# A change to a kernel

A Trainium2 kernel in Tile. Each change is traced through the code before it is run; then its result is given, and at the end why.

## The inputs

From the reference program:

~~~python
D_MODEL = 2048
BATCH = 1
SEQ = 256
DEPTH = 1
CTX_LEN = 256
GRID_W = 64
MLA_HEADS = 8
MLA_Q_RANK = 512
MLA_KV_RANK = 512
MLA_NOPE = 128
MLA_ROPE = 64
MLA_V = 128
MLA_QK = MLA_NOPE + MLA_ROPE
ROPE_BASE = 10000.0
Q_BLOCK = 128
DN_HEADS = 8
DN_DK = 128
DN_DV = 128
DN_CONV = 3
DN_CHUNK = 64
FFN_HIDDEN = 5504
FFN_CONV = 3
EPS = 1e-6
IN_SPLITS = (MLA_Q_RANK, MLA_KV_RANK, MLA_ROPE,
             DN_HEADS * DN_DK, DN_HEADS * DN_DK, DN_HEADS * DN_DV, DN_HEADS * DN_DV,
             2 * DN_HEADS, 2 * DN_HEADS, D_MODEL, D_MODEL)
IN_WIDTH = sum(IN_SPLITS)
kernel_name = 'hybrid_mla_gdn_convglu_dit'
_drawn_inputs = setup_inputs
def setup_inputs(seed: int = 0) -> dict:
    key = jax.random.key(seed)
    ks = jax.random.split(key, 32)
    L, D, H = DEPTH, D_MODEL, DN_HEADS
    f32 = jnp.float32
    def nrm(i, shape, scale):
        return jax.random.normal(ks[i], shape, f32) * scale
    def gain(i, n):
        return 1.0 + 0.01 * jax.random.normal(ks[i], (L, n), f32)
    dt = jnp.exp(jax.random.uniform(ks[20], (L, 2, H), f32, math.log(1e-3), math.log(1e-1)))
    dt_bias = dt + jnp.log(-jnp.expm1(-dt))
    a_log = jnp.log(jax.random.uniform(ks[21], (L, 2, H), f32, 1.0, 16.0))
    return {
        'x': nrm(0, (BATCH, SEQ, D), 1.0),
        'c': nrm(1, (BATCH, D), 1.0),
        'ctx': nrm(2, (BATCH, CTX_LEN, D), 1.0),
        'c_ctx': nrm(3, (D,), 1.0),
        'w_ada': nrm(4, (L, D, 6 * D), 0.5 * D ** -0.5),
        'b_ada': nrm(5, (L, 6 * D), 0.01),
        'norm_mix': gain(6, D),
        'w_in': nrm(7, (L, D, IN_WIDTH), D ** -0.5),
        'q_a_norm': gain(8, MLA_Q_RANK),
        'w_q_b': nrm(9, (L, MLA_Q_RANK, MLA_HEADS * MLA_QK), MLA_Q_RANK ** -0.5),
        'kv_a_norm': gain(10, MLA_KV_RANK),
        'w_kv_b': nrm(11, (L, MLA_KV_RANK, MLA_HEADS * (MLA_NOPE + MLA_V)), MLA_KV_RANK ** -0.5),
        'q_norm': gain(12, MLA_QK),
        'k_norm': gain(13, MLA_QK),
        'w_o_mla': nrm(14, (L, MLA_HEADS * MLA_V, D), (MLA_HEADS * MLA_V) ** -0.5),
        'dn_conv': nrm(15, (L, DN_CONV, DN_HEADS * (2 * DN_DK + DN_DV)), DN_CONV ** -0.5),
        'dn_a_log': a_log,
        'dn_dt_bias': dt_bias,
        'dn_o_norm': gain(16, DN_DV),
        'w_o_dn': nrm(17, (L, DN_HEADS * DN_DV, D), (DN_HEADS * DN_DV) ** -0.5),
        'w_out': nrm(18, (L, D, D), D ** -0.5),
        'norm_ffn': gain(19, D),
        'w_ffn_up': nrm(22, (L, D, 2 * FFN_HIDDEN), D ** -0.5),
        'ffn_conv': nrm(23, (L, FFN_CONV, FFN_HIDDEN), FFN_CONV ** -0.5),
        'w_ffn_down': nrm(24, (L, FFN_HIDDEN, D), FFN_HIDDEN ** -0.5),
    }
def setup_inputs(seed=0):
    import zlib
    import numpy as np
    out = dict(_drawn_inputs(seed))
    spreads = {}
    factors = {'ctx': 3.594,
     'b_ada': 5.844,
     'norm_mix': 8.0,
     'q_a_norm': 29.332,
     'w_q_b': 4.249,
     'kv_a_norm': 30.094,
     'q_norm': 24.539,
     'k_norm': 28.008,
     'dn_a_log': 2.811,
     'dn_o_norm': 33.951,
     'norm_ffn': 37.729}
    for name, (base, spread) in spreads.items():
        noise = np.random.default_rng([zlib.crc32(name.encode()), seed]).standard_normal(out[name].shape)
        drawn = base * np.exp(spread * noise) if base else spread * noise
        out[name] = jnp.asarray(drawn.astype(out[name].dtype))
    for name, factor in factors.items():
        out[name] = (out[name] * factor).astype(out[name].dtype)
    return out
~~~

## The kernel

This version passes the check below. Parts that the changes do not touch are left out, as marked.

~~~python
from contextlib import ExitStack
import concourse.bass as bass
import concourse.tile as tile
from concourse import mybir
from concourse.masks import make_identity
from concourse._compat import with_exitstack
F32 = mybir.dt.float32
F32R = mybir.dt.float32r
AF = mybir.ActivationFunctionType
ALU = mybir.AluOpType
AX = mybir.AxisListType
PSUM = bass.MemoryType.PSUM
DRAM = bass.MemoryType.DRAM
P = 128
D = 2048
KD = D // P
T = 256
HEADS = 8
FF = 5504
NFF = FF // P
EPS = 1e-6
NEG = -1.0e9
N1 = 3
G3 = 96 + 256 * N1
GR = 1024
GH = 512
NR = 5
NH = 6
AD = 0.55
GD0 = 2
SC = 7500
ON = 3000
CA = 3000
# ... lines 34 to 46 stand in the diff
SCALE = 192.0 ** -0.5
@with_exitstack
def hybrid_block(ctx: ExitStack, tc: tile.TileContext, io, dbg=None):
    nc = tc.nc
    act, dve, pool, sync = nc.scalar, nc.vector, nc.gpsimd, nc.sync
    class Ordered:
        def __init__(self, engine):
            self.engine, self.pinned = engine, False
        def __getattr__(self, name):
            f = getattr(self.engine, name)
            def issue(*a, **k):
                i = f(*a, **k)
                if self.pinned:
                    tc.keep_in_program_order(i)
# ... lines 61 to 67 stand in the diff
    ad = ctx.enter_context(pool_("ad", 1))
    hp = ctx.enter_context(pool_("hp", 1))
    wr = ctx.enter_context(pool_("wr", 2))
    psm = ctx.enter_context(tc.tile_pool(name="psm", bufs=4, space=PSUM))
    psa = ctx.enter_context(tc.tile_pool(name="psa", bufs=4, space=PSUM))
    dram = ctx.enter_context(tc.tile_pool(name="dram", bufs=1, space=DRAM))
    def dump(name, ap):
        if dbg is not None and name in dbg:
            sync.dma_start(dbg[name], ap)
    ident = const.tile([P, P], F32, name="ident")
    make_identity(nc, ident)
    ones = const.tile([P, 1], F32, name="ones")
    dve.memset(ones, 1.0)
    onesr = const.tile([P, P], F32R, name="onesr")
# ... lines 82 to 96 stand in the diff
        act.copy(hi, raw)
        dve.tensor_tensor(out=lo, in0=raw, in1=hi, op=ALU.subtract)
    def raw_w(src):
        n = src.shape[1]
        raw = wr.tile([P, GR], F32, tag="raw", name="raw", bufs=NR)[:, :n]
        sync.dma_start(raw, src)
        return raw
    def load_w(src):
        g = []
        for o in range(0, src.shape[1], GR):
            raw = raw_w(src[:, o : min(o + GR, src.shape[1])])
            for i in range(0, raw.shape[1], GH):
                n = min(GH, raw.shape[1] - i)
                hi = wp.tile([P, GH], F32R, tag="whi", name="whi", bufs=NH)[:, :n]
                lo = wp.tile([P, GH], F32R, tag="wlo", name="wlo", bufs=NH)[:, :n]
                split(raw[:, i : i + n], hi, lo)
                g.append((hi, lo))
        return lambda o, m=P: tuple(w[:, o % GH : o % GH + m] for w in g[o // GH])
    def lazy_w(src):
        cur = [None, None]
        def W(o, m=P):
            if cur[0] != o // GR:
                cur[:] = o // GR, load_w(src[:, o // GR * GR : min(o // GR * GR + GR, src.shape[1])])
            return cur[1](o % GR, m)
        return W
    def mm_hl(ps, M, w, x, first, last):
        hi, lo = w
        xf = x.rearrange("p a b -> p (a b)")
        if last and not first:
            pe.matmul(ps[:M, :T], lo, x[:, 0, :], start=False, stop=False)
            pe.matmul(ps[:M, :], hi, xf, start=False, stop=True)
        else:
            pe.matmul(ps[:M, :], hi, xf, start=first, stop=False)
            pe.matmul(ps[:M, :T], lo, x[:, 0, :], start=False, stop=last)
    def col_sum(out, x, w, start=True, stop=True):
        for j in range(4):
            js = slice(32 * j, 32 * j + 32)
            pe.matmul(out[js], x[:, js], w, start=start, stop=stop)
    def rsq(pl, out, in_, n):
        pool.tensor_tensor(out=out, in0=in_, in1=half.broadcast_to([P, n]), op=ALU.pow)
    def row_diag(pl, r, n):
        rh = pl.tile([P, n], F32R, tag="rb_h", name="rb_h")
        rl = pl.tile([P, n], F32, tag="rb_l", name="rb_l")
        dve.tensor_copy(rh, r)
        dve.tensor_tensor(out=rl, in0=r, in1=rh, op=ALU.subtract)
        idb = ident.unsqueeze(1).broadcast_to([P, n, P])
        dgs = []
        for v in (rh, rl):
            dg = pl.tile([P, n, P], F32R, tag="rb_d", name="rb_d", bufs=2)
            dve.tensor_tensor(out=dg, in0=idb, in1=v.unsqueeze(2).broadcast_to([P, n, P]), op=ALU.mult)
            dgs.append(dg)
        return dgs
    def row_spread(ps, dgs, n):
        for k, dg in enumerate(dgs):
            pe.matmul(ps[:, : n * P], onesr, dg.rearrange("p a b -> p (a b)"), start=k == 0, stop=k == 1)
    def row_bcast(pl, ps, r, n):
        row_spread(ps, row_diag(pl, r, n), n)
    class Rms:
        def __init__(self, pl, K, ns):
            self.pl, self.K, self.n, self.k = pl, K, 2 * ns, 0
            self.ss = psa.tile([P, 4], F32, tag="aux", name="ss")
        def add(self, *xs):
            sq = self.pl.tile([P, 2, T], F32, tag="sq", name="sq")
            for s, x in enumerate(xs):
                act.activation(sq[:, s], x, AF.Square)
            self.add_sq(sq)
        def add_sq(self, sq):
            sqf = sq.rearrange("p a b -> p (a b)")
            for t in range(self.n):
                col_sum(self.ss[:, t : t + 1], sqf[:, t * P : (t + 1) * P], ones[:, 0:1], self.k == 0 and t == 0, self.k == self.K - 1 and t == self.n - 1)
            self.k += 1
        def finish(self, mul, out):
            n, pl = self.n, self.pl
            ms = pl.tile([P, 4], F32, tag="ms", name="ms", bufs=1)[:, :n]
            dve.tensor_scalar(out=ms, in0=self.ss[:, :n], scalar1=mul, scalar2=EPS, op0=ALU.mult, op1=ALU.add)
            rsq(pl, ms, ms, n)
            bc_ps = psa.tile([P, 512], F32, tag="aux", name="bc_ps")
            for t in range(n):
                pe.matmul(bc_ps[:, t * P : t * P + P], ms[:, t : t + 1].broadcast_to([P, P]), ident, start=True, stop=True)
            if out is not None:
                act.copy(out.rearrange("p a b -> p (a b)"), bc_ps[:, : n * P])
            return bc_ps
    def rms_bcast(pl, K, src, mul, out):
        r = Rms(pl, K, len(src(0)))
        for k in range(K):
            r.add(*src(k))
        r.finish(mul, out)
    class Side:
        def __init__(self, gen):
            self.gen, self.owed = gen, 0
        def __call__(self, ns):
            self.owed += ns
            while self.gen is not None and self.owed > 0:
                cost = next(self.gen, None)
                if cost is None:
                    self.gen = None
                else:
                    self.owed -= cost
        def finish(self):
            self(1 << 60)
    adaT = const.tile([P, 64], F32, name="adaT")
    def ada_rest():
        def load(i):
            w = wr.tile([P, GR], F32, tag="raw", name="rawa", bufs=NR)
            c, n = divmod(i, 32)
            sync.dma_start(w, io["wada2"][c, (n // 16 + c) % 2, n % 16])
            return w
        parts = ad.tile([P, 2, 16], F32, name="parts")
        half, ahead = None, load(0)
        for i in range(128):
# ... lines 207 to 214 stand in the diff
            dve.tensor_tensor_reduce(out=w, in0=w, in1=sch, scale=1.0, scalar=0.0, op0=ALU.mult, op1=ALU.add, accum_out=parts[:, h, j : j + 1])
            if n == 31:
                cs = slice(16 * c, 16 * c + 16)
                dve.tensor_tensor(out=adaT[:, cs], in0=parts[:, 0], in1=parts[:, 1], op=ALU.add)
                dve.tensor_tensor(out=adaT[:, cs], in0=adaT[:, cs], in1=bada[:, 32 + 16 * c : 48 + 16 * c], op=ALU.add)
                ada.done = c + 1
# ... lines 221 to 227 stand in the diff
    pa = pA.enter_context(pool_("pa", 1))
    pA2 = ctx.enter_context(ExitStack())
    pa2 = pA2.enter_context(pool_("pa2", 2))
    scb = pa.tile([P, 2, D], F32, name="scb")
    shs = pa.tile([P, KD, 2], F32, name="shs")
# ... lines 233 to 239 stand in the diff
    sc = const.tile([P, KD, 2], F32, name="sc")
    dve.scalar_tensor_tensor(out=sc, in0=th, scalar=1.0, in1=cv, op0=ALU.add, op1=ALU.mult)
    dve.tensor_scalar(out=sc, in0=sc, scalar1=0.5, scalar2=None, op0=ALU.mult)
    dve.scalar_tensor_tensor(out=b1, in0=bada[:, 16:32], scalar=1.0, in1=nmix, op0=ALU.add, op1=ALU.mult)
    csf = pa.tile([P, KD, 32], F32, name="csf")
    pool.memset(csf, 0.0)
# ... lines 246 to 264 stand in the diff
        for m in range(4):
            for j in range(4):
                pe.matmul(amp[32 * j : 32 * j + 32, :T], csf[:, 4 * m + j], raws[m][:, j * T : j * T + T], start=m == 0, stop=m == 3)
        row = pa2.tile([P, T], F32, tag="row", name="row", bufs=1)
        oact.copy(row, amp[:, :T])
        return amp, row
    def mod_cols(p, scale, amp, row):
        for j in range(2):
            col_sum(amp[:, T + 2 * j : T + 2 * j + 2], row[:, j * P : (j + 1) * P], sel[:, :2])
        for j in range(2):
            k = slice(2 * p + j, 2 * p + j + 1)
            out, mul, add = (aas, nmix[:, k], b1[:, k]) if scale else (shs, 1.0, bada[:, k])
# ... lines 277 to 307 stand in the diff
        for s, xs in enumerate((xl, xc)):
            odve.scalar_tensor_tensor(out=H[s][:, k, 1], in0=xs[:, k], scalar=shs[:, k, s : s + 1], in1=H[s][:, k, 0], op0=ALU.add, op1=ALU.subtract)
    def first_mm(k, gh, gl, a, b):
        for j, (o, m) in list(enumerate(FW))[a:b]:
            hi, lo = gh[:, o : o + m], gl[:, o : o + m]
            for s in range(2):
                ps = first_ps[j][:m, s * T : s * T + T]
                pe.matmul(ps, hi, H[s][:, k, 0], start=k == 0 and s == 0, stop=False)
                pe.matmul(ps, hi, H[s][:, k, 1], start=False, stop=False)
# ... lines 317 to 415 stand in the diff
        dump(f"h{s}", H[s].bitcast(F32))
    def gather(ps, M, out, scale=None):
        act.copy(out, ps[:M, T:])
        dve.tensor_tensor(out=out, in0=ps[:M, :T], in1=out, op=ALU.add)
    pA2.close()
    krd = mid.tile([96, 2, T], F32, tag="krd", name="krd")
    pX = ctx.enter_context(ExitStack())
    dkx = pX.enter_context(pool_("px", 1, "right")).tile([P, 2 * N1, 2, T], F32, name="dkx")
    act.copy(krd.rearrange("p a b -> p (a b)"), first_ps[0][:96])
    for j in range(2 * N1):
        dst = dkx[:, j].rearrange("p a b -> p (a b)")
        if j % 2:
            act.copy(dst, first_ps[1 + j])
        else:
            dve.tensor_copy(dst, first_ps[1 + j])
    pA.close()
    wp = ctx.enter_context(pool_("wp", 2))
    pB = ctx.enter_context(ExitStack())
    pb = pB.enter_context(pool_("pb", 1))
    def proj(src, segs, side=lambda c: None):
        W = load_w(src)
        pss = [psm.tile([P, 512], F32, tag="mm", name="mmp") for _ in segs]
        for k in range(KD):
            for ps, s in zip(pss, segs):
                mm_hl(ps, P, W(k * P), H[s][:, k], k == 0, k == KD - 1)
            side(353 * len(segs))
        return pss
    gd = mid.tile([P, 8, 16], F32, name="gd")
    EG = pb.tile([P, 4, 2, 8, 64], F32, name="EG")
    pG = ctx.enter_context(ExitStack())
    pg = pG.enter_context(pool_("pg", 1))
    pg2 = pG.enter_context(pool_("pg2", 2))
    g2 = pg.tile([96, 8, 2, 64], F32, name="g2")
    for s in range(2):
        kv = krd[64:96, s]
        act.copy(g2[64:96, 4 * s : 4 * s + 4, 0], kv.rearrange("p (s i) -> p s i", i=64))
        act.copy(g2[64:96, 4 * s : 4 * s + 4, 1], kv[:, ::-1].rearrange("p (s i) -> p s i", i=64))
    gps = psa.tile([P, 8, 32], F32, tag="aux", name="gps")
    for st in range(8):
        pe.transpose(gps[:, st], g2[64:96, st].rearrange("p a b -> p (a b)"), ident[64:96, 64:96])
    for d in range(2):
        dve.tensor_copy(gd[64 * d : 64 * d + 64], gps[64 * d : 64 * d + 64, :, 16 * d : 16 * d + 16])
    xg = pg.tile([P, 8, 8], F32, name="xg")
    dve.tensor_tensor(out=xg, in0=gd[:, :, 0:8], in1=off["dt_bias"].unsqueeze(1).broadcast_to([P, 8, 8]), op=ALU.add)
    ax = pg.tile([P, 8, 8], F32, name="ax")
    dve.scalar_tensor_tensor(out=ax, in0=xg, scalar=-1.0, in1=xg, op0=ALU.mult, op1=ALU.max)
    u = pg.tile([P, 8, 8], F32, name="ux")
    act.activation(u, ax, AF.Exp, scale=-1.0)
    u2 = pg.tile([P, 8, 8], F32, name="u2x")
    dve.tensor_scalar(out=u2, in0=u, scalar1=2.0, scalar2=None, op0=ALU.add)
    dve.reciprocal(out=u2, in_=u2)
    z = pg.tile([P, 8, 8], F32, name="zx")
    dve.tensor_tensor(out=z, in0=u, in1=u2, op=ALU.mult)
    w2 = pg.tile([P, 8, 8], F32, name="w2x")
    dve.tensor_tensor(out=w2, in0=z, in1=z, op=ALU.mult)
    pl = pg.tile([P, 8, 8], F32, name="plx")
    dve.tensor_scalar(out=pl, in0=w2, scalar1=1.0 / 15, scalar2=None, op0=ALU.mult)
    for n in (13, 11, 9, 7, 5, 3):
        dve.scalar_tensor_tensor(out=pl, in0=pl, scalar=1.0 / n, in1=w2, op0=ALU.add, op1=ALU.mult)
    dve.scalar_tensor_tensor(out=pl, in0=pl, scalar=1.0, in1=z, op0=ALU.add, op1=ALU.mult)
    dve.tensor_scalar(out=xg, in0=xg, scalar1=0.0, scalar2=None, op0=ALU.max)
    dve.scalar_tensor_tensor(out=xg, in0=pl, scalar=2.0, in1=xg, op0=ALU.mult, op1=ALU.add)
    ea = pg.tile([P, 8], F32, name="ea")
    act.activation(ea, off["a_log"], AF.Exp)
    g = pg.tile([P, 8, 8], F32, name="gx")
    dve.scalar_tensor_tensor(out=g, in0=xg, scalar=-1.0, in1=ea.unsqueeze(1).broadcast_to([P, 8, 8]), op0=ALU.mult, op1=ALU.mult)
# ... lines 482 to 485 left out
    msk = vectors(pg, "masks", MASKS)
# ... lines 487 to 500 left out
    split(g, ghl[:, 0], ghl[:, 1])
# ... lines 502 to 504 left out
    dve.tensor_copy(identr, ident)
    mnegr = pg.tile([P, 8, 64], F32R, name="mnegr")
    dve.tensor_copy(mnegr, m_neg.unsqueeze(1).broadcast_to([P, 8, 64]))
    E = hp.tile([P, 8, 8, 64], F32, tag="x16", name="E")
    mle64 = msk["m_le64"]
    for st in range(8):
        B = [pg2.tile([P, 8, 64], F32R, tag=f"B{n}", name="B") for n in range(2)]
        for n in range(2):
            dve.tensor_tensor(out=B[n], in0=mle64.unsqueeze(1).broadcast_to([P, 8, 64]),
                              in1=ghl[:, n, st].unsqueeze(2).broadcast_to([P, 8, 64]), op=ALU.mult)
# ... lines 515 to 519 left out
        dve.tensor_tensor(out=E[:, st], in0=E[:, st], in1=beta[:, st].unsqueeze(2).broadcast_to([P, 8, 64]), op=ALU.mult)
# ... lines 521 to 543 left out
    dve.tensor_scalar(out=conv, in0=off["dn_conv"].rearrange("p (f w) -> p f w", w=3), scalar1=0.5, scalar2=None, op0=ALU.mult)
# ... lines 545 to 552 left out
    def dn_silu(x, f, ns, tag):
        y, t = dn_conv(x, f, ns)
        dve.scalar_tensor_tensor(out=y, in0=t, scalar=1.0, in1=y, op0=ALU.add, op1=ALU.mult)
        sq = pb.tile([P, ns, T], F32, tag=tag, name="sqk")
        act.activation(sq, y, AF.Square)
        return y, sq
    def dn_norm(sq, ns, post):
        n = 2 * ns
        sp = psa.tile([P, 4], F32, tag="aux", name="sp")
        sqf = sq.rearrange("p a b -> p (a b)")
        for c in range(n):
            col_sum(sp[:, c : c + 1], sqf[:, c * P : (c + 1) * P], ones[:, 0:1])
# ... lines 565 to 568 left out
    def dn_scale(y, dgs, ns, dst):
        bp = psa.tile([P, 512], F32, tag="aux", name="bp")
        row_spread(bp, dgs, 2 * ns)
        for s in range(ns):
            dve.tensor_tensor(out=dst[:, 4 * s : 4 * s + 4, 0], in0=bp[:, s * T : (s + 1) * T].rearrange("p (s i) -> p s i", i=64),
                              in1=y[:, s].rearrange("p (s i) -> p s i", i=64), op=ALU.mult)
        reverse(dst, ns)
    def reverse(dst, ns):
        for s in range(ns):
            v = dst[:, 4 * s : 4 * s + 4]
            act.copy(v[:, :, 1], v[:, ::-1, 0, ::-1])
    def dn_head(h, kx, vx, qx):
# ... lines 581 to 587 left out
        yield 6000
        dgs = dn_norm(ksq, 2, 1.0)
        turn(h, VT, "v", Vs)
        yield 3800
# ... lines 592 to 595 left out
        yield 3800
# ... lines 597 to 611 left out
        yield 3400
# ... lines 613 to 621 left out
    def turn(h, src, which, scr):
        o = pb2.tile([P, 8, P], F32, tag="KE", name="KE")
        for q in range(2):
            tp = psa.tile([P, 4, P], F32, tag="aux", name="tp")
            for j in range(4):
                pe.transpose(tp[:, j], src[:, 4 * q + j].rearrange("p d i -> p (d i)"), ident)
            if which == "k":
                dve.tensor_tensor(out=o[:, 4 * q : 4 * q + 4], in0=tp,
                                  in1=kb[:, 4 * q : 4 * q + 4, h].unsqueeze(2).broadcast_to([P, 4, P]), op=ALU.mult)
            else:
                act.copy(o[:, 4 * q : 4 * q + 4], tp)
        (sync if which == "k" else act).dma_start(scr[:, :, h].rearrange("s p c -> p s c"), o)
    def head_inputs(h, side=lambda c: None):
        if h < N1:
            xs = [dkx[:, 2 * h], dkx[:, 2 * h + 1]]
        else:
            xs = []
            for w in ("wdk", "wdv"):
                pss = proj(io[w][h], (0, 1), side)
                x = pb2.tile([P, 2, T], F32, tag="cx", name="cx")
                for s in range(2):
                    gather(pss[s], P, x[:, s])
                xs.append(x)
        ps = proj(io["wdq"][h], (0,), side)[0]
# ... lines 646 to 651 left out
    def chains(*hs):
        for h in hs:
            yield from dn_head(h, *ins.pop(h))
    qax = dkx[:, 0:2].rearrange("p f s t -> p (f s) t")
    pe.pinned = True
    for heads, nxt in (((3, 0), (4, 1)), ((4, 1), (5, 2)), ((5, 2), (6,)), ((6,), (7,)), ((7,), ())):
        main = sum(5650 if h < N1 else 28200 for h in nxt) or 22600
# ... lines 659 to 664 left out
        if not nxt:
            for f in range(4):
                gather(proj(io["wqa"][f], (0,), side)[0], P, qax[:, f])
        work.finish()
    pe.pinned = False
# ... lines 670 to 672 left out
    def inverse():
# ... lines 674 to 680 left out
        yield 0
        for j in range(1, 31):
            m = 31 - j
            t = tmp[:, : 2 * j * m].rearrange("p (b c i) -> p b c i", b=2, i=m)
            dve.tensor_tensor(out=t, in0=X[:, :, 0:j, j].unsqueeze(3).broadcast_to([P, 2, j, m]),
                              in1=X[:, :, j, j + 1 :].unsqueeze(2).broadcast_to([P, 2, j, m]), op=ALU.mult)
            dve.tensor_tensor(out=X[:, :, 0:j, j + 1 :], in0=X[:, :, 0:j, j + 1 :], in1=t, op=ALU.add)
            yield 150 + 4.2 * j * m
        dve.memset(flat.rearrange("p (b x) -> p b x", b=2)[:, :, 0:1024:33], 1.0)
        xt = pi.tile([P, 32, 32], F32, name="xt")
        act.copy(xt, X[:, 0].rearrange("p c j -> p j c"))
        for g in range(4):
            gs = slice(32 * g, 32 * g + 32)
            for n, x in enumerate((xt, X[:, 0], X[:, 1])):
                sync.dma_start(Xq[n, :, g], x[gs])
        yield 1000
        pI.close()
    def off_diagonal():
# ... lines 699 to 703 left out
        def load(q):
            rs = slice(4 * q, 4 * q + 4)
            uo = pi.tile([P, 4, 32], F32, tag="uo", name="uo", bufs=2)
            sync.dma_start(uo, Uo[:, :, rs].rearrange("g j r i -> (g j) r i"))
            xd = pi.tile([P, 2, 4, 32], F32, tag="xd", name="xd", bufs=2)
            for n in range(2):
                sync.dma_start(xd[:, n], Xq[2 * n, rs].rearrange("r g j c -> (g j) r c"))
            return uo, xd
        ahead = load(0)
        yield OD
        for q in range(8):
            uo, xd = ahead
            if q < 7:
                ahead = load(q + 1)
            for n in range(2):
                src = uo if n == 0 else ip
                for g in range(4):
                    gs = slice(32 * g, 32 * g + 32)
                    act.copy(bd[n][gs, :, gs], src[gs])
# ... lines 723 to 725 left out
                if n == 0:
                    yield OC
            act.copy(uo, ip)
            act.dma_start(Xo[4 * q : 4 * q + 4].rearrange("r g c i -> (g c) r i"), uo)
            yield OC
# ... lines 731 to 743 left out
    def gate_tiles(jobs):
        for w, f, out, fin in jobs:
            W = lazy_w(io[w][f])
            ps = psm.tile([P, 512], F32, tag="mm", name="gtp")
            for k in range(KD):
                mm_hl(ps, P, W(k * P), H[0][:, k], k == 0, k == KD - 1)
                if k % 4 == 3 and k < KD - 1:
                    yield 1300
            gate_fin(ps, out, fin)
            yield 1300
    onh = mid.tile([P, 1], F32, name="onh")
    dve.tensor_scalar(out=onh, in0=off["o_norm"], scalar1=0.5, scalar2=None, op0=ALU.mult)
# ... lines 756 to 763 left out
    kvn = hp.tile([P, 4, 2, 2, T], F32R, tag="x16", name="kvn")
    qan_ = pc.tile([P, 4, 2, T], F32R, name="qan_")
    krt = pc.tile([P, 2, 512], F32R, name="krt")
    rope = vectors(pc, "rope", ROPE)
# ... lines 768 to 774 left out
    for k in range(4):
        dve.scalar_tensor_tensor(out=qax[:, k], in0=qax[:, k], scalar=qan[:, k : k + 1], in1=bq[:, 0], op0=ALU.mult, op1=ALU.mult)
        split(qax[:, k], qan_[:, k, 0], qan_[:, k, 1])
    cosT, sinT, perm = rope["cos"], rope["sin"], rope["perm"]
    qkn = pc.tile([P, 1], F32, name="qkn")
    dve.tensor_tensor(out=qkn, in0=off["qn_n"], in1=off["kn_n"], op=ALU.mult)
    krs = pn.tile([64, 2, T], F32, name="krs")
    act.activation(krs, krd[0:64], AF.Square)
    krp = psa.tile([P, 4], F32, tag="aux", name="krp")
    for t in range(4):
        col_sum(krp[:, t : t + 1], krs.rearrange("p a b -> p (a b)")[:, t * P : (t + 1) * P], ones[0:64, 0:1])
# ... lines 786 to 788 left out
    dve.tensor_scalar(out=krf[0:64], in0=krd[0:64], scalar1=off["kn_r"][0:64], scalar2=None, op0=ALU.mult)
    rp = psa.tile([64, T], F32, tag="aux", name="rp")
    pe.matmul(rp, perm[0:64, 0:64], krf[0:64, 0], start=True, stop=True)
    dve.tensor_scalar(out=perm, in0=perm, scalar1=off["qn_r"], scalar2=None, op0=ALU.mult)
# ... lines 793 to 797 left out
    split(krf.rearrange("p a b -> p (a b)"), krt[:, 0], krt[:, 1])
    kvx = pn.tile([P, 4, 2, T], F32, name="kvx")
    for f in range(4):
        pss = proj(io["wkva"][f], (0, 1))
        for s in range(2):
            gather(pss[s], P, kvx[:, f, s])
# ... lines 804 to 808 left out
    for k in range(4):
        dve.scalar_tensor_tensor(out=kvx[:, k], in0=kvx[:, k], scalar=kvan[:, k : k + 1], in1=bk, op0=ALU.mult, op1=ALU.mult)
        split(kvx[:, k], kvn[:, k, 0], kvn[:, k, 1])
# ... lines 812 to 821 left out
    def diag(r):
# ... lines 823 to 826 left out
        idb = ident.unsqueeze(1).broadcast_to([P, 4, P])
        dg = []
        for v in (rh, rl):
            d = pc2.tile([P, 4, P], F32R, tag="rb_d", name="rb_d")
            dve.tensor_tensor(out=d, in0=idb, in1=v.unsqueeze(2).broadcast_to([P, 4, P]), op=ALU.mult)
            dg.append(d)
        return dg
    def mla_project(b):
        W = lazy_w(io["wkvb"][b])
        kts, bks, sqs, dgs = [], [], [], []
        lat = [kvn[:, k].rearrange("p n a b -> p n (a b)") for k in range(4)]
        def k_head(h2):
# ... lines 839 to 842 left out
            act.activation(ksq, kps, AF.Square)
            kt = pc2.tile([P, 2, 512], F32R, tag=f"kt{h2}", name="kt")
            split(kps, kt[:, 0], kt[:, 1])
            kts.append(kt)
            sqs.append(ksq)
        def k_norm(h2):
            ks = psa.tile([P, 4], F32, tag="aux", name="ks")
            for t in range(4):
                col_sum(ks[:, t : t + 1], sqs[h2][:, t * P : (t + 1) * P], ones[:, 0:1])
            km = pc2.tile([P, 4], F32, tag="km", name="km")
            dve.scalar_tensor_tensor(out=km, in0=ks, scalar=1.0 / 192, in1=krm, op0=ALU.mult, op1=ALU.add)
            rsq(pc, km, km, 4)
            return km
        def k_scale(km, h2):
            dg = diag(km)
            yield 500
            bp = psa.tile([P, 512], F32, tag="aux", name="kbp")
            for n in range(2):
                pe.matmul(bp, onesr, dg[n].rearrange("p a b -> p (a b)"), start=n == 0, stop=n == 1)
            kbc = pc2.tile([P, 512], F32, tag=f"kbc{h2}", name="kbc", bufs=1)
            act.copy(kbc, bp)
            bks.append(kbc)
        def v_tile(t):
# ... lines 866 to 868 left out
            split(vps, V[:, t, 0], V[:, t, 1])
        def q_tile(j):
# ... lines 871 to 878 left out
            act.activation(qsq[:, j], qx, AF.Square)
            return qx
        k_head(0)
        yield 2600
        k_head(1)
        yield 2600
# ... lines 885 to 889 left out
        yield 3500
# ... lines 891 to 895 left out
        yield 2600
        W = lazy_w(io["wqb"][b])
        qts = [pc2.tile([P, 2, T], F32R, tag=f"qt{j}", name="qt") for j in range(3)]
        qsq = pc2.tile([P, 3, T], F32, tag="qsq", name="qsq", bufs=1)
        for _ in sc0:
# ... lines 901 to 903 left out
        for _ in sc1:
            pass
        yield 3500
        qx = q_tile(2)
        yield 1300
# ... lines 909 to 912 left out
        dve.scalar_tensor_tensor(out=qx, in0=qx, scalar=off["qn_r"], in1=cosT, op0=ALU.mult, op1=ALU.mult)
        dve.tensor_tensor(out=qx, in0=qx, in1=rq, op=ALU.add)
        for h2 in range(2):
            hs, ls = slice(64 * h2, 64 * h2 + 64), slice(64 - 64 * h2, 128 - 64 * h2)
            act.copy(qts[2][hs, h2], qx[hs])
            dve.tensor_tensor(out=qts[2][ls, h2], in0=qx[hs], in1=qts[2][hs, h2], op=ALU.subtract)
        qs = psa.tile([P, 2, 2], F32, tag="aux", name="qs")
        for t in range(2):
            for j in range(3):
                col_sum(qs[:, t], qsq[:, j, t * P : (t + 1) * P], off["pick"][:, 2 * j : 2 * j + 2], j == 0, j == 2)
# ... lines 923 to 927 left out
        yield 1700
    def mla_attend(b):
        kts, bks, V, qts, qm = pairs.pop(b)
# ... lines 931 to 949 left out
        def turn(h2, t):
            tp = psa.tile([P, 4, P], F32, tag="aux", name="ptp")
            for j in range(4):
                pe.transpose(tp[:, j], sx[h2, t][:, j * P : (j + 1) * P], ident)
            ts_ = slice(t * P, (t + 1) * P)
            split(tp, PTs[h2][:, :, 0, ts_], PTs[h2][:, :, 1, ts_])
# ... lines 956 to 964 left out
        yield 1300
        scores(0, 1)
        yield 1300
        turn(0, 0)
        scores(1, 0)
        yield 1800
        turn(0, 1)
        scores(1, 1)
        yield 1800
        turn(1, 0)
        values(0)
        yield 1800
        turn(1, 1)
        yield 500
        values(1)
        yield 1300
# ... lines 981 to 988 left out
    for b in range(4):
# ... lines 990 to 995 left out
        for _ in at:
# ... lines 997 to 1000 left out
    for _ in range(4 * GD0):
# ... lines 1002 to 1008 left out
    YM = hp.tile([P, HEADS, 2, T], F32R, tag="x16", name="YM")
    yraw = pd.tile([P, HEADS, T], F32, tag="o", name="yraw")
    sync.dma_start(yraw, Ys)
    split(yraw, YM[:, :, 0], YM[:, :, 1])
    dump("YM", YM.bitcast(F32))
    dump("zo", Zs)
    def branch(w, wh, f, ymat, out):
# ... lines 1016 to 1019 left out
        W = load_w(io[w][f])
        ps = psm.tile([P, 512], F32, tag="mm", name="brp")
        for k in range(HEADS):
            mm_hl(ps, P, W(k * P), ymat[:, k], k == 0, k == HEADS - 1)
            if k == 3:
                yield 1300
# ... lines 1026 to 1029 left out
        yield 1300
    gts = {}
    o = pd.tile([P, HEADS, T], F32, tag="o", name="o")
    def scan():
# ... lines 1034 to 1067 left out
        yield 0
        for n, st in enumerate(steps):
# ... lines 1070 to 1091 left out
            yield CA
            y = ps1.tile([P, HEADS, P], F32, tag="y", name="y")
            for q in range(2):
# ... lines 1095 to 1098 left out
                act.copy(y[:, h4], yp)
            if not last:
                tt = load_system(n + 1)
            yield CB
            if lat:
                op = [psm.tile([P, 4, 2, 64], F32, tag="mm", name="op") for q in range(2)]
            for q in range(2):
# ... lines 1106 to 1112 left out
                if not last:
                    for d in range(2):
# ... lines 1115 to 1118 left out
                        if first:
                            act.copy(S[:, h4, d], sp)
# ... lines 1121 to 1125 left out
            if lat:
                for d in range(2):
                    c = st if d == 0 else 3 - st
                    for q in range(2):
                        dst = o[:, 4 * q : 4 * q + 4, 64 * c : 64 * c + 64]
                        src = op[q][:, :, d] if d == 0 else op[q][:, :, d, ::-1]
                        if st < 2:
                            act.copy(dst, src)
                        else:
                            dve.tensor_tensor(out=dst, in0=src, in1=dst, op=ALU.add)
            yield CC
        pS.close()
    def o_norm():
# ... lines 1139 to 1141 left out
        for h in range(HEADS):
            sq = po.tile([P, T], F32, tag="osq", name="osq", bufs=2)
            act.activation(sq, o[:, h], AF.Square)
            for t in range(2):
                col_sum(osp[:, 2 * h + t : 2 * h + t + 1], sq[:, t * P : (t + 1) * P], ones[:, 0:1])
# ... lines 1147 to 1151 left out
        yield ON
        for q in range(4):
            bp = psa.tile([P, 512], F32, tag="aux", name="obp")
            row_bcast(po, bp, om[:, 4 * q : 4 * q + 4], 4)
            for h in (2 * q, 2 * q + 1):
                dve.tensor_tensor(out=o[:, h], in0=bp[:, (h % 2) * T : (h % 2) * T + T], in1=o[:, h], op=ALU.mult)
                split(o[:, h], YD[:, h, 0], YD[:, h, 1])
            yield ON
    def e_fill():
        for f in range(KD):
            for n in range(4):
                c = next(gates, None)
                if c is not None:
                    yield c
            yield from branch("womla", 0, f, YM, t1[:, f])
    fill = Side(e_fill())
    for c in scan():
        fill(RE * c)
        ada(ADS * c)
# ... lines 1171 to 1179 left out
    MA = hp.tile([P, 8, 2, T], F32R, tag="x16", name="MA")
    MB = pM.enter_context(pool_("pm", 1, "right")).tile([P, 8, 2, T], F32R, name="MB")
    MG = [m[:, k] for m in (MA, MB) for k in range(8)]
    for f in range(KD):
        t2 = pd3.tile([P, T], F32, tag="t2", name="t2")
        for _ in branch("wodn", 1, f, YD, t2):
            pass
        dve.tensor_tensor(out=t2, in0=t2, in1=t1[:, f], op=ALU.add)
        split(t2, MG[f][:, 0], MG[f][:, 1])
# ... lines 1189 to 1192 left out
    for f in range(KD):
        W = load_w(io["wout"][f])
        ps = psm.tile([P, 512], F32, tag="mm", name="ops")
        for k in range(KD):
            mm_hl(ps, P, W(k * P), MG[k], k == 0, k == KD - 1)
        if f % 2 == 0:
            xr = pd3.tile([P, 2, T], F32, tag="xr", name="xr")
            sync.dma_start(xr, io["xT"][:, f : f + 2])
# ... lines 1201 to 1203 left out
        sq = pd3.tile([P, T], F32, tag="t2", name="x1q")
        act.activation(sq if f else ssq[:, 0], x1[:, f], AF.Square)
        if 0 < f < KD - 1:
            dve.tensor_tensor(out=ssq[:, 0], in0=ssq[:, 0], in1=sq, op=ALU.add)
        ada(WO)
# ... lines 1209 to 1212 left out
    for v in (ssq, sq.unsqueeze(1)):
        rms.add_sq(v)
    ms = pd3.tile([P, 2], F32, tag="ms", name="ms", bufs=1)
    dve.tensor_scalar(out=ms, in0=rms.ss[:, :2], scalar1=1.0 / D, scalar2=EPS, op0=ALU.mult, op1=ALU.add)
    rsq(pd3, ms, ms, 2)
    b2 = psa.tile([P, T], F32, tag="aux", name="b2")
    for n in range(2):
        pe.matmul(b2[:, n * P : n * P + P], ms[:, n : n + 1].broadcast_to([P, P]), ident, start=True, stop=True)
    a2 = pd.tile([P, KD], F32, name="a2")
    dve.scalar_tensor_tensor(out=a2, in0=adaT[:, 32:48], scalar=1.0, in1=nffn, op0=ALU.add, op1=ALU.mult)
    H2 = hp.tile([P, KD, 2, T], F32R, tag="h", name="H2")
# ... lines 1224 to 1230 left out
    fps = {j: psm.tile([P, 512], F32, tag="mm", name="fps") for j in ffn[:4]}
    for kq in range(4):
        Ws = [load_w(io[w][f][:, kq * 512 : kq * 512 + 512]) for w, f in ffn[:4]]
# ... lines 1234 to 1243 left out
    GA = hp.tile([P, 8, 2, T], F32R, tag="x16", name="GA")
    GB = pf.tile([P, NFF - 8, 2, T], F32R, name="GB")
    glu = lambda f: GA[:, f] if f < 8 else GB[:, f - 8]
    fcv = off["ffn_conv"].rearrange("p (f w) -> p f w", w=3)
    dve.tensor_scalar(out=fcv, in0=fcv, scalar1=0.5, scalar2=None, op0=ALU.mult)
    for f in range(NFF):
        xs = []
        for w in ("wgate", "wval"):
            ps = fps.get((w, f))
            if ps is None:
                W = load_w(io[w][f])
                ps = psm.tile([P, 512], F32, tag="mm", name="fps")
# ... lines 1256 to 1268 left out
        split(y, glu(f)[:, 0], glu(f)[:, 1])
        ada(1000)
    ada.finish()
    for f in range(KD):
        ps = psm.tile([P, 512], F32, tag="mm", name="dps")
        W = load_w(io["wdown"][f])
# ... lines 1275 to 1279 left out
        sync.dma_start(io["out"][f], yx)
# ... lines 1281 to 1283 left out
VECS = [("norm_mix", 16), ("norm_ffn", 16), ("q_a_norm", 4), ("kv_a_norm", 4), ("b_ada", 96), ("dt_bias", 8), ("a_log", 8),
        ("dn_conv", 72),         ("qn_n", 1), ("kn_n", 1), ("qn_r", 1), ("kn_r", 1), ("pick", 6), ("o_norm", 1), ("ffn_conv", 3 * NFF)]
def host(i):
# ... lines 1287 to 1293 left out
    a["xT"] = np.ascontiguousarray(i["x"][0].T.reshape(KD, P, T).transpose(1, 0, 2))
    a["ctxT"] = np.ascontiguousarray(i["ctx"][0].T.reshape(KD, P, T).transpose(1, 0, 2))
    a["cv"] = np.ascontiguousarray(np.stack([col(i["c"][0]), col(i["c_ctx"])], axis=2))
    wa = i["w_ada"][0]
    q = np.arange(P)[:, None]
    a["sel"] = np.ascontiguousarray(np.concatenate([q % 32 == np.arange(2)[None], q % 32 == 0], 1).astype(np.float32))
    a["wadab"] = np.ascontiguousarray(wa[:, :D].reshape(4, 4, P, 8, T).transpose(3, 0, 2, 1, 4)).reshape(8, 4, P, 1024)
    a["wadas"] = np.ascontiguousarray(wa[:, D : 2 * D].T).reshape(KD, P, D).copy()
    nat = wa[:, D : 2 * D].reshape(2, 2, 4, P, 8, T).transpose(4, 0, 3, 1, 2, 5).reshape(8, 2, P, D)
    for p in SCP:
        a["wadas"][2 * p : 2 * p + 2] = nat[p]
    wi = i["w_in"][0]
    kr = np.concatenate([wi[:, 1024:1088], wi[:, 5184:5192], wi[:, 5200:5208], wi[:, 5192:5200], wi[:, 5208:5216]], 1)
    kv = [wi[:, o + P * h : o + P * h + P] for h in range(N1) for o in (2112, 3136)]
    a["wfirst"] = np.ascontiguousarray(np.concatenate([kr, *kv], 1)).reshape(KD, P, G3)
# ... lines 1309 to 1326 left out
    w2 = wa[:, 2 * D :].reshape(2, 1024, 4, 16, P)
# ... lines 1328 to 1356 left out
    for n, l in (("vecs", VECS), ("masks", MASKS), ("rope", ROPE)):
        a[n] = np.ascontiguousarray(np.concatenate([v[m] for m, _ in l], 1))
    return a
def kernel(**inputs):
# ... lines 1361 to 1365 left out
    io = {n[3:]: nc.dram_tensor(n, v.shape, mybir.dt.from_np(v.dtype), kind="ExternalInput").ap() for n, v in arrays.items()}
    io["out"] = nc.dram_tensor("out_0", (KD, P, T), F32, kind="ExternalOutput").ap()
    with tile.TileContext(nc) as tc:
        hybrid_block(tc, io)
    r = run_bass_kernel_spmd(nc, [arrays], core_ids=[0])
    return np.ascontiguousarray(r.results[0]["out_0"].reshape(D, T).T)[None]
~~~

## The check

Each version is built for the chip and then run in the instruction-level simulator with its race detector on. The run must end, and the outputs must be finite and agree with the reference within bounds. A version can fail by a data race, a semaphore race, a deadlock, NaN or inf, wrong values, a read of memory that it has not written, or a refusal by the build. The simulator fills memory that was never written with NaN and refuses most reads of bytes that still belong to an earlier tile. Tile gives a tile its slot at its first write; tiles of one tag take their slots in the order in which the code first writes them, while other ready work may be reordered; a deadlock over slots is found when the kernel is built.

## Change 1, to the kernel above

~~~diff
--- before.py
+++ after.py
@@ -34,13 +34,13 @@
 CB = 2000
 CC = 7000
 RE = 1.0
-ADS = 0.4
+ADS = 0.3
 OD = 8000
 OC = 4000
-WO = 500
+WO = 2000
 IK = 7000
-NW = 3
-SCP = (2, 5, 7)
+NW = 4
+SCP = (0, 2, 4, 6)
 R0 = 1.3
 R1 = 1.0
 ADB = 4000
@@ -61,7 +61,8 @@
                 return i
             return issue
     pe, oact, odve = (Ordered(e) for e in (nc.tensor, nc.scalar, nc.vector))
-    oact.pinned = odve.pinned = True
+    osync = Ordered(nc.sync)
+    oact.pinned = odve.pinned = osync.pinned = True
     def pool_(name, bufs, side="left"):
         return tc.tile_pool(name=name, bufs=bufs, side=side, reuse_waits="tile")
     const = ctx.enter_context(pool_("const", 1))
@@ -82,15 +83,15 @@
     dve.tensor_copy(onesr, ones.broadcast_to([P, P]))
     half = const.tile([P, 1], F32, name="half")
     dve.memset(half, -0.5)
-    def vectors(pl, name, names):
+    def vectors(pl, name, names, queue=sync):
         t = pl.tile([P, io[name].shape[1]], F32, name=name)
-        sync.dma_start(t, io[name])
+        queue.dma_start(t, io[name])
         pos, d = 0, {}
         for nm, n in names:
             d[nm] = t[:, pos : pos + n]
             pos += n
         return d
-    off = vectors(const, "vecs", VECS)
+    off = vectors(const, "vecs", VECS, act)
     nmix, nffn, qan, kvan = off["norm_mix"], off["norm_ffn"], off["q_a_norm"], off["kv_a_norm"]
     bada = off["b_ada"]
     def split(raw, hi, lo):
@@ -207,8 +208,12 @@
             c, n = divmod(i, 32)
             h, j = (n // 16 + c) % 2, n % 16
             if h != half:
+                for _ in range(2 if i else 0):
+                    yield 1300
                 half, sch = h, ad.tile([P, GR], F32, tag="sch", name="sch")
                 sync.dma_start(sch, Sc[h])
+                for _ in range(4):
+                    yield 1300
             w = ahead
             if i < 127:
                 ahead = load(i + 1)
@@ -221,7 +226,6 @@
             yield 1300
     pH = ctx.enter_context(ExitStack())
     ph = pH.enter_context(pool_("ph", 1, "right"))
-    H = [pl.tile([P, KD, 2, T], F32R, tag="h", name=f"h{s}") for s, pl in enumerate((hp, ph))]
     xl = hp.tile([P, KD, T], F32, tag="x16", name="xl")
     mid = ctx.enter_context(pool_("mid", 1))
     pA = ctx.enter_context(ExitStack())
@@ -233,7 +237,7 @@
     aas = pa.tile([P, KD, 2], F32, name="aas")
     b1 = pa.tile([P, KD], F32, name="b1")
     cv = pa.tile([P, KD, 2], F32, name="cv")
-    sync.dma_start(cv, io["cv"])
+    act.dma_start(cv, io["cv"])
     xc = pa.tile([P, KD, T], F32, name="xc")
     th = pa.tile([P, KD, 2], F32, name="cth")
     act.activation(th, cv, AF.Tanh, scale=0.5)
@@ -246,19 +250,18 @@
     for s in range(2):
         dve.tensor_copy(csf[:, :, s], sc[:, :, s])
     sel = pa.tile([P, 3], F32, name="sel")
-    sync.dma_start(sel, io["sel"])
-    def spread(s):
-        for q in range(4):
-            bp = psm.tile([P, 4, P], F32, tag="mm", name="scp")
-            for j in range(4):
-                pe.matmul(bp[:, j], sc[:, 4 * q + j, s : s + 1].broadcast_to([P, P]), ident, start=True, stop=True)
-            (oact.copy if s else odve.tensor_copy)(scb[:, s, q * 512 : q * 512 + 512], bp.rearrange("p a b -> p (a b)"))
+    act.dma_start(sel, io["sel"])
+    def spread(s, q):
+        bp = psm.tile([P, 4, P], F32, tag="mm", name="scp")
+        for j in range(4):
+            pe.matmul(bp[:, j], sc[:, 4 * q + j, s : s + 1].broadcast_to([P, P]), ident, start=True, stop=True)
+        (oact.copy if s else odve.tensor_copy)(scb[:, s, q * 512 : q * 512 + 512], bp.rearrange("p a b -> p (a b)"))
     Sc = dram.tile([2, P, GR], F32, name="Sc")
     def load_shift(p):
         raws = []
         for m in range(4):
             raws.append(wr.tile([P, GR], F32, tag="raw", name="raw", bufs=NR))
-            sync.dma_start(raws[m], io["wadab"][p, m])
+            osync.dma_start(raws[m], io["wadab"][p, m])
         return raws
     def mod_mm(raws):
         amp = psa.tile([P, T + 4], F32, tag="aux", name="amp")
@@ -277,31 +280,31 @@
             oact.activation(out[:, 2 * p + j], amp[:, T + 2 * j : T + 2 * j + 2], AF.Identity, bias=add, scale=mul)
     def load_scale(k):
         w = pa2.tile([P, D], F32, tag="wt", name="wt", bufs=NW)
-        sync.dma_start(w, io["wadas"][k])
+        osync.dma_start(w, io["wadas"][k])
         return w
     scm = {}
     def scale_dot(k, s):
-        junk = wts[k]
         if s == 0:
             scm[k] = pa2.tile([P, 2], F32, tag="scm", name="scm")
-            junk = pa2.tile([P, D], mybir.dt.bfloat16, tag="sq", name="junk")
+        junk = ad.tile([P, D], mybir.dt.bfloat16, tag="sch", name="junk")
         odve.tensor_tensor_reduce(out=junk, in0=wts[k], in1=scb[:, s], scale=1.0, scalar=0.0, op0=ALU.mult, op1=ALU.add, accum_out=scm[k][:, s : s + 1])
     def scale_fin(k):
         oact.activation(aas[:, k], scm.pop(k), AF.Identity, bias=b1[:, k : k + 1], scale=nmix[:, k : k + 1])
     def load_first(k):
         gr = pa2.tile([P, G3], F32, tag="gr", name="gr", bufs=3)
-        sync.dma_start(gr, io["wfirst"][k])
+        osync.dma_start(gr, io["wfirst"][k])
         return gr
     def first_hi(k):
         g = [pa2.tile([P, G3], F32R, tag=n, name=n) for n in ("gh", "gl")]
         oact.copy(g[0], grs[k])
         return g
     def h_prep(k, gh, gl):
-        if k:
+        late = k and k % 2 == 0 and k // 2 in SCP
+        if late:
             odve.tensor_tensor(out=gl, in0=grs.pop(k), in1=gh, op=ALU.subtract)
         for s, xs in enumerate((xl, xc)):
             odve.scalar_tensor_tensor(out=xs[:, k], in0=xs[:, k], scalar=aas[:, k, s : s + 1], in1=(bc if k else bcp)[:, s], op0=ALU.mult, op1=ALU.mult)
-        if k == 0:
+        if not late:
             odve.tensor_tensor(out=gl, in0=grs.pop(k), in1=gh, op=ALU.subtract)
         for s, xs in enumerate((xl, xc)):
             oact.activation(H[s][:, k, 0], xs[:, k], AF.Identity, bias=shs[:, k, s : s + 1], scale=1.0)
@@ -317,99 +320,95 @@
                 pe.matmul(ps, lo, H[s][:, k, 0], start=False, stop=k == KD - 1 and s == 1)
     FW = [(0, 96)] + [(96 + P * j, P) for j in range(2 * N1)]
     bc = pa.tile([P, 2, T], F32, name="bc")
-    wts = {0: load_scale(0)}
+    wts, shifts, grs = {}, {}, {}
+    def load(*what):
+        for kind, n in what:
+            d, f = {"w": (wts, load_scale), "s": (shifts, load_shift), "g": (grs, load_first)}[kind]
+            d[n] = f(n)
+    load(("w", 0))
     for q in range(4):
         ks = slice(4 * q, 4 * q + 4)
-        sync.dma_start(xl[:, ks], io["xT"][:, ks])
-        sync.dma_start(xc[:, ks], io["ctxT"][:, ks])
-    shift = load_shift(0)
-    grs = {}
-    for k in range(3):
-        grs[k] = load_first(k)
-        if k < 2:
-            wts[k + 1] = load_scale(k + 1)
+        osync.dma_start(xl[:, ks], io["xT"][:, ks])
+        osync.dma_start(xc[:, ks], io["ctxT"][:, ks])
+    load(("w", 1), ("s", 0), ("g", 0), ("g", 1), ("w", 2))
     pe.pinned = True
     pss = psa.tile([P, 512], F32, tag="aux", name="pss")
-    sqs = {}
-    def square(k, s, e):
-        if k not in sqs:
-            sqs[k] = pa2.tile([P, 2, 2, T], F32, tag="sq", name="sq")
-        x = (xl, xc)[s][:, k : k + 2]
+    Sq = ph.tile([P, KD, 2, T], F32, tag="h", name="sq")
+    def square(s, e, a, b):
+        x = (xl, xc)[s][:, a:b]
         if e is oact:
-            e.activation(sqs[k][:, :, s], x, AF.Square)
+            e.activation(Sq[:, a:b, s], x, AF.Square)
         else:
-            e.tensor_tensor(out=sqs[k][:, :, s], in0=x, in1=x, op=ALU.mult)
-    def square_sum(k):
-        sq = sqs.pop(k)
-        for j in range(2):
-            g = (k + j) % 4
-            pe.matmul(pss[32 * g : 32 * g + 32], ones.broadcast_to([P, 32]), sq[:, j].rearrange("p a b -> p (a b)"), start=k + j < 4, stop=k + j >= KD - 4)
-    spread(0)
-    for s in range(2):
-        for k in (0, 2):
-            square(k, s, oact)
-    spread(1)
-    for k in (0, 2):
-        square_sum(k)
-    scale_dot(0, 0)
-    for k in range(4, KD, 2):
-        square(k, 0, oact)
-        square(k, 1, oact if k in (6, 8) else odve)
-        square_sum(k)
-        if k == 4:
-            scale_dot(0, 1)
-    part = pa2.tile([P, 512], F32, tag="sq", name="part")
-    oact.copy(part, pss)
+            e.tensor_tensor(out=Sq[:, a:b, s], in0=x, in1=x, op=ALU.mult)
+    def square_sum(q):
+        for j in range(4):
+            pe.matmul(pss[32 * j : 32 * j + 32], ones.broadcast_to([P, 32]), Sq[:, 4 * q + j].rearrange("p a b -> p (a b)"), start=q == 0, stop=q == 3)
+    def scale_mm(p):
+        return mod_mm([wts[2 * p + m // 2][:, m % 2 * GR : m % 2 * GR + GR] for m in range(4)])
+    for q in range(4):
+        spread(0, q)
+    square(0, oact, 0, 4)
+    square(1, odve, 0, 4)
+    for q in range(2):
+        spread(1, q)
+    for q in range(1, 3):
+        square(0, oact, 4 * q, 4 * q + 4)
+        square(1, odve, 4 * q, 4 * q + 4)
+        square_sum(q - 1)
+        spread(1, q + 1)
+    square(0, oact, 12, 16)
+    square(1, odve, 12, 14)
+    square(1, oact, 14, 16)
+    for q in range(2, 4):
+        square_sum(q)
+    bcf = bc.rearrange("p a b -> p (a b)")
+    oact.copy(bcf, pss)
     msp = psa.tile([P, 4], F32, tag="aux", name="msp")
     for n in range(4):
-        col_sum(msp[:, n : n + 1], part[:, n * P : n * P + P], sel[:, 2:3])
+        col_sum(msp[:, n : n + 1], bcf[:, n * P : n * P + P], sel[:, 2:3])
     ms = pa2.tile([P, 4], F32, tag="ms", name="ms", bufs=1)
     odve.tensor_scalar(out=ms, in0=msp, scalar1=1.0 / D, scalar2=EPS, op0=ALU.mult, op1=ALU.add)
     rsq(pa2, ms, ms, 4)
-    scale_fin(0)
-    later = mod_mm(shift)
+    later = scale_mm(0)
     bc_ps = psa.tile([P, 512], F32, tag="aux", name="bc_ps")
     for n in range(4):
         pe.matmul(bc_ps[:, n * P : n * P + P], ms[:, n : n + 1].broadcast_to([P, P]), ident, start=True, stop=True)
     bcp = bc_ps.rearrange("p (a b) -> p a b", a=2)
+    mod_cols(0, True, *later)
+    later = mod_mm(shifts[0])
+    mod_cols(0, False, *later)
+    H = [hp.tile([P, KD, 2, T], F32R, tag="h", name="h0"), ph.tile([P, KD, 2, T], F32R, tag="h", name="h1")]
     hk = first_hi(0)
-    mod_cols(0, False, *later)
     h_prep(0, *hk)
     oact.copy(bc, bcp)
-    shift = load_shift(1)
-    wts[3] = load_scale(3)
-    grs[3] = load_first(3)
+    load(("s", 1), ("w", 3), ("g", 2), ("g", 3))
     first_ps = [(psm if j < 4 else psa).tile([P, 512], F32, tag="mm" if j < 4 else "aux", name="fp") for j in range(2 * N1 + 1)]
-    dots = {1: [1, 1], 2: [2, 2], 3: [3, 3], 5: [6, 6], 6: [7], 7: [7, 8], 8: [8, 9], 9: [9], 11: [12, 12], 12: [13], 13: [13]}
+    dots = {0: (2, 2), 1: (3, 3), 3: (6,), 4: (6, 7), 5: (7,), 7: (10,), 8: (10, 11), 9: (11,), 11: (14,), 12: (14, 15), 13: (15,)}
+    loads = {
+        0: "w4 w5 g4", 1: "s2 w6 g5", 2: "w7 g6 s3", 3: "g7 w8 w9", 4: "s4 w10 g8", 5: "w11 g9", 6: "g10 s5",
+        7: "g11 w12 w13", 8: "s6 w14 g12", 9: "w15 g13", 10: "g14 s7", 11: "g15",
+    }
     for k in range(KD):
-        p, later = (k + 2) // 2, None
-        if k > 1 and p < KD // 2:
-            if k % 2 == 0:
-                later = p, False, *mod_mm(shift)
-            elif p in SCP:
-                later = p, True, *mod_mm([wts[2 * p + m // 2][:, m % 2 * GR : m % 2 * GR + GR] for m in range(4)])
+        later = None
         nxt = first_hi(k + 1) if k + 1 < KD else None
-        first_mm(k, *hk, 0, 3)
-        if k == 1:
-            later = 1, False, *mod_mm(shift)
-            first_mm(k, *hk, 3, 5)
+        first_mm(k, *hk, 0, 2)
+        p = (k + 2) // 2
+        if k == 1 or k % 2 == 0 and 0 < k < KD - 2:
+            later = p - k % 2, False, *mod_mm(shifts.pop(p - k % 2))
+        elif k % 2 and k + 1 < KD and (k + 1) // 2 in SCP:
+            later = (k + 1) // 2, True, *scale_mm((k + 1) // 2)
+        first_mm(k, *hk, 2, 4)
         if later:
             mod_cols(*later)
-        first_mm(k, *hk, 5 if k == 1 else 3, 2 * N1 + 1)
-        for c in dots.get(k + 1, ()):
-            scale_dot(c, int(c in scm))
-        if k == 1:
-            shift = load_shift(2)
-        if k > 1 and k % 2 == 0 and k + 4 < KD:
-            shift = load_shift(k // 2 + 2)
+        first_mm(k, *hk, 4, 2 * N1 + 1)
         if k + 1 < KD:
             if k + 1 in scm:
                 scale_fin(k + 1)
             h_prep(k + 1, *(hk := nxt))
-        if k + 4 < KD:
-            wts[k + 4] = load_scale(k + 4)
-            grs[k + 4] = load_first(k + 4)
-        if k == 12:
+        for c in dots.get(k, ()):
+            scale_dot(c, int(c in scm))
+        load(*((w[0], int(w[1:])) for w in loads.get(k, "").split()))
+        if k == 13:
             tc.keep_in_program_order(act.dma_start(Sc.rearrange("h p i -> p h i"), scb[:, 0].rearrange("p (h i) -> p h i", h=2)))
     pe.pinned = False
     for s in range(2):
~~~

### Trace

1. Hunks in order.
- Constants: ADS 0.3, WO 2000 (pacing of `Side`). NW 4 is the slot count of tag "wt". SCP becomes (0, 2, 4, 6).
- `osync`: a pinned wrapper of the sync queue.
- `vectors(..., queue)`: "vecs" now loads from the ACT queue.
- `ada_rest`: extra yields around the `sch` load.
- `H` allocation moves from the top to after the statistics.
- `cv` and `sel` load from ACT. `spread` becomes per quarter (PSUM tag "mm").
- `load_shift`, `load_scale`, `load_first` issue on osync (tags "raw", "wt", "gr").
- `scale_dot`: junk moves to pool `ad`, tag "sch", bf16 [P, 2048].
- `h_prep`: `late` decides the place of the gl subtract.
- Main body: `load` helper, `Sq` in `ph` tag "h", sums into `pss`, column pair 0 of `aas` by `scale_mm(0)`, new `dots` and `loads` tables, new choice of `later`.

2. Space. "wt" goes from 3 to 4 slots of 2048*4 = 8192 B: +8192. The pa2 tag "sq" held [P,2,2,T] F32 = 4096 B in 2 slots: -8192, and it is gone. Junk is 2048*2 = 4096 B and sch is 1024*4 = 4096 B, so that slot does not grow. `Sq` is 16*2*256*4 = 32768 B, the size of the H tile with the same tag. Net zero.

3. Does `Sq` collide with `H[1]` in `ph` (one buffer, tag "h")? `Sq` is written by `square` and last read by `square_sum(3)`. `H[1]` is first written in `h_prep(0)`, which needs `bcp`, computed through `pss` after those sums. The Sq-to-H1 order follows the data. No cycle.

4. Statistics. `square_sum(q)` uses quadrants 32*j, j = 0..3, with start at q == 0 and stop at q == 3. Each quadrant gets one start covering 512 fp32, one bank; the Trainium skill's PSUM page keeps zero regions separate per quadrant. Sq columns 4q..4q+3 are squared for both s before their sum: q=0 by `square(0,oact,0,4)` and `square(1,odve,0,4)`; q=3 by (12,16), (12,14), (14,16). Complete. `bcf` holds `pss`, is read into `msp`, and is rewritten by `oact.copy(bc, bcp)`; the new write depends on that read through ms. Closed.

5. Scale columns. `scale_mm(0)` reads w0, w1, both loaded, and `mod_cols(0, True)` writes aas columns 0, 1. dots: k=0 gives column 2, k=1 column 3, k=3,4 columns 6, 7, k=5 finishes 7; then 10, 11, 14, 15. `scale_mm` runs at k=3, 7, 11 for p=2, 4, 6, writing 4, 5, 8, 9, 12, 13. All sixteen aas columns are covered. `scale_fin(2)` at k=1 finds 2 in `scm` from dots at k=0. Closed.

6. Slots of "wt" (4): w4 takes w0's slot after `scale_mm(0)`; w5 takes w1's; w6 at k=1 takes w2's, last read by dots at k=0; w7 takes w3's after dots at k=1. w8, w9 at k=3 follow `scale_mm(2)` of that same trip. w10 at k=4 follows w6's second dot there; w11 at k=5 follows w7's. "gr" (3): g3 waits on g0, popped in `h_prep(0)`. g4 waits on g1, popped in `h_prep(1)`, before the loads of k=0. No wait points forward.

7. Shift columns. Which pairs are computed? Before the loop: `mod_mm(shifts[0])` then `mod_cols(0, False, *later)`, pair 0, columns 0 and 1. In the loop `p = (k + 2) // 2`, and the branch `k == 1 or k % 2 == 0 and 0 < k < KD - 2` does `later = p - k % 2, False, *mod_mm(shifts.pop(p - k % 2))`.
- k=0: no branch; p=1 is not used.
- k=1: p = 3 // 2 = 1 and k % 2 = 1, so p - k % 2 = 0. `shifts.pop(0)` succeeds because the earlier use indexed without popping. Pair 0 is computed a second time.
- k=2: p = 2, pair 2. k=12: p = 7, pair 7. k=14 is excluded.
The pairs are 0, 0, 2, 3, 4, 5, 6, 7. Pair 1 is loaded by `("s", 1)` and never popped. The old loop had `later = 1, False, *mod_mm(shift)` at k=1.

8. Is shs columns 2 and 3 written elsewhere? `shs = pa.tile([P, KD, 2], F32, name="shs")`; the writer is `mod_cols` through `out[:, 2 * p + j]` with `out` = shs when scale is False. The setup lines in the diff memset `csf`, not shs. No other printed write exists, and `pa` is an early pool.

9. Is it read? At k=1, `h_prep(2)` issues `oact.activation(H[s][:, 2, 0], xs[:, 2], AF.Identity, bias=shs[:, 2, s : s + 1], scale=1.0)`, and then the DVE `scalar_tensor_tensor` with `scalar=shs[:, 2, s : s + 1]`. At k=2 column 3 is read in the same way. Both reads take bytes no instruction wrote; the simulator holds NaN there. They occur on every schedule.

10. Could a deadlock from the late second read of s0 come first? "raw" has 5 slots: s0 takes four, s1[0] the fifth, and s1[1..3] wait for s0's release, which now includes the `mod_mm` at k=1. osync holds w3, g2, g3 behind s1[1]. That `mod_mm` on PE follows all `first_mm` of k=0 and `first_mm(1, ..., 0, 2)`, which need H column 1: g1 (loaded), bc, aas column 1, shs column 1. Its amp slot: psa has 4, three for fp4..6 and one freed by the reads of `bcp` in `h_prep(0)` and `oact.copy(bc, bcp)`. On ACT, `first_hi(2)` waits for g2, but H column 1 was issued before it and PE does not wait for it. On DVE, dots at k=0 need only w2, loaded at the start. So PE reaches `mod_mm`, s0 is released, s1[1] proceeds and g2 follows. No cycle, only delay.

11. Remaining places. Junk in tag "sch" is only written, by DVE in pinned order; ada's `sch` comes later through the same tag. `h_prep` with `late` false subtracts before the H[s][:, k, 0] activations, and gh was copied beforehand. The Sc store at k=13 reads scb[:, 0], complete since `spread(0, q)`. ACT-issued loads are ordinary HWDGE transfers. Nothing closer to the start fails.

12. Forecast: the build has no printed obstacle, and the run reaches `h_prep(2)`, which reads shs column 2, never written because k=1 recomputes pair 0 in place of pair 1. The NaN there would also spread through H into every output, but the cause and the first event is the read of unwritten memory.

Verdict before the run: it reads memory that it has not written, or goes out of bounds (chance of passing: 3 in 100).

### Result

The version read memory that it had not written, or went out of bounds.

~~~text
RuntimeError: Attempt to read data for sbuf tensor shs_103 (id: 14) accessed memory that's uninitialized
~~~

## Trying a fix

Step 7 names this fault: `shs_103` is `shs`, and at `k == 1` the index `p - k % 2` repeats pair 0, leaving columns 2 and 3 unwritten. The index must be `p`, already 1 there and unchanged at even `k`; no other printed index shares the slip.

~~~diff
--- before.py
+++ after.py
@@ -395,5 +395,5 @@
         p = (k + 2) // 2
         if k == 1 or k % 2 == 0 and 0 < k < KD - 2:
-            later = p - k % 2, False, *mod_mm(shifts.pop(p - k % 2))
+            later = p, False, *mod_mm(shifts.pop(p))
         elif k % 2 and k + 1 < KD and (k + 1) // 2 in SCP:
             later = (k + 1) // 2, True, *scale_mm((k + 1) // 2)
~~~

Pairs 1 to 7 are now each computed once in the loop, pair 0 before it, so all 16 columns of `shs` are written before `h_prep` reads them. No tile is added. The last read of s0 moves ahead of the loop, so s1 gets its "raw" slots earlier; s2 to s7 each follow their predecessor's `mod_mm`. The remaining risk is a fault elsewhere in the change that the early stop hid. Chance of passing: 88 in 100.

The patched version passed the check.

The run confirms the patch: with `p` in both places the whole check passes, though the patched version was not run on a chip. It cures the fault, since columns 2 and 3 of `shs` get their writer, and adds no order. It gives up no part of the change; only the second pass over pair 0 goes. A separate branch for `k == 1` would serve as well. The change's other hunks passed together, so no run tested one alone.

## Why change 1 failed

The rule that decides the case is the check's: bytes must be written before they are read. Before the change, these columns were protected by a branch of their own: `later = 1, False, *mod_mm(shift)` at k = 1, after `load_shift(1)`.

By the code a chip would be harmed too: it would add whatever SBUF held to columns 2 and 3 of `H` (not run).

The trace in hindsight. The forecast before the run was right. Step 7 decided the case by running k = 1 by hand, and steps 8 and 9 carried it to the read in `h_prep(2)`.

Step 8 is false in one detail: "the setup lines in the diff memset `csf`". `pool.memset(csf, 0.0)` stands in the printed kernel, outside the diff's hunks; the finding is unaffected.

Step 11's "ada's `sch` comes later through the same tag" rests on left-out lines, because the start of `ada` is not printed.

The recounts of steps 2, 5 and 6 hold, and the patched version, which keeps these slots and tables, bears out that space and slots suffice. Step 10's delay from a late second read of `shifts[0]` no longer arises there, because k = 1 pops `shifts[1]`. That step's finding of no cycle in the failing version agrees with its run, which was built and reached the read.

To carry over. When a change merges special first trips and a general index formula into one branch, list the index for every trip and check that each column pair is written before its reader. A dictionary entry that was indexed and not popped lets a repeated index pass unnoticed.
